# A change to a kernel

A Trainium2 kernel in Tile for eight cores. Each change is traced through the code before it is run; then its result is given, and at the end why.

## The inputs

From the reference program:

~~~python
D_MODEL = 1024
BATCH = 1
SEQ = 256
DEPTH = 4
GRID_W = 64
CTX_LEN = 256
N_MIXERS = 3
N_ATTN_LAYERS = (DEPTH + 2) // N_MIXERS
N_POOL_LAYERS = (DEPTH + 1) // N_MIXERS
N_RET_LAYERS = DEPTH // N_MIXERS
ATTN_HEADS = 16
ATTN_KV_HEADS = 4
ATTN_GROUP = ATTN_HEADS // ATTN_KV_HEADS
HEAD_DIM = D_MODEL // ATTN_HEADS
WINDOW = 128
ATTN_BLOCK = 128
ROPE_BASE = 10000.0
NEG_INF = -1e30
POOL_WINDOWS = (2, 4, 8, 16)
POOL_GROUPS = len(POOL_WINDOWS)
POOL_GROUP_DIM = D_MODEL // POOL_GROUPS
RET_HEADS = 4
RET_DK = D_MODEL // RET_HEADS
RET_DV = 2 * RET_DK
RET_CHUNK = 128
RET_BWD_OFFSET = 0.5
FFN_HIDDEN = ((8 * D_MODEL + 3 * 256 - 1) // (3 * 256)) * 256
NORM_EPS = 1e-6
kernel_name = 'hybrid_interleaved_dit_block'
_drawn_inputs = setup_float32
def setup_float32(seed: int = 0) -> dict:
    key = jax.random.key(0)
    ks = jax.random.split(key, 20)
    def nrm(k, shape, scale):
        return jax.random.normal(k, shape, jnp.float32) * scale
    qkv_cols = (ATTN_HEADS + 2 * ATTN_KV_HEADS) * HEAD_DIM
    ret_cols = 2 * RET_HEADS * RET_DK + 3 * RET_HEADS * RET_DV
    return {
        'x': nrm(ks[0], (BATCH, SEQ, D_MODEL), 1.0),
        'c': nrm(ks[1], (BATCH, D_MODEL), 1.0),
        'ctx': nrm(ks[2], (BATCH, CTX_LEN, D_MODEL), 1.0),
        'c_ctx': nrm(ks[3], (D_MODEL,), 1.0),
        'ada_w': nrm(ks[4], (DEPTH, D_MODEL, 6 * D_MODEL), 0.5 * D_MODEL ** -0.5),
        'ada_b': nrm(ks[5], (DEPTH, 6 * D_MODEL), 0.02),
        'norm_mix': 1.0 + nrm(ks[6], (DEPTH, D_MODEL), 0.1),
        'norm_ffn': 1.0 + nrm(ks[7], (DEPTH, D_MODEL), 0.1),
        'attn_w_qkv': nrm(ks[8], (N_ATTN_LAYERS, D_MODEL, qkv_cols), D_MODEL ** -0.5),
        'attn_w_o': nrm(ks[9], (N_ATTN_LAYERS, ATTN_HEADS * HEAD_DIM, D_MODEL), (ATTN_HEADS * HEAD_DIM) ** -0.5),
        'attn_q_norm': 1.0 + nrm(ks[10], (N_ATTN_LAYERS, HEAD_DIM), 0.1),
        'attn_k_norm': 1.0 + nrm(ks[11], (N_ATTN_LAYERS, HEAD_DIM), 0.1),
        'attn_sink': nrm(ks[12], (N_ATTN_LAYERS, ATTN_HEADS), 1.0),
        'pool_w': nrm(ks[13], (N_POOL_LAYERS, POOL_GROUPS, POOL_GROUP_DIM, POOL_GROUP_DIM), POOL_GROUP_DIM ** -0.5),
        'pool_scale': 1.0 + nrm(ks[14], (N_POOL_LAYERS, D_MODEL), 0.1),
        'ret_w_in': nrm(ks[15], (N_RET_LAYERS, D_MODEL, ret_cols), D_MODEL ** -0.5),
        'ret_w_o': nrm(ks[16], (N_RET_LAYERS, RET_HEADS * RET_DV, D_MODEL), (RET_HEADS * RET_DV) ** -0.5),
        'ffn_w_gate': nrm(ks[17], (DEPTH, D_MODEL, FFN_HIDDEN), D_MODEL ** -0.5),
        'ffn_w_up': nrm(ks[18], (DEPTH, D_MODEL, FFN_HIDDEN), D_MODEL ** -0.5),
        'ffn_w_down': nrm(ks[19], (DEPTH, FFN_HIDDEN, D_MODEL), FFN_HIDDEN ** -0.5),
    }
def setup_float32(seed=0):
    import zlib
    import numpy as np
    out = dict(_drawn_inputs(seed))
    spreads = {}
    factors = {'attn_q_norm': 8.0, 'attn_k_norm': 8.0, 'attn_sink': 8.0}
    for name, (base, spread) in spreads.items():
        noise = np.random.default_rng([zlib.crc32(name.encode()), seed]).standard_normal(out[name].shape)
        drawn = base * np.exp(spread * noise) if base else spread * noise
        out[name] = jnp.asarray(drawn.astype(out[name].dtype))
    for name, factor in factors.items():
        out[name] = (out[name] * factor).astype(out[name].dtype)
    return out
def setup_inputs():
    return {k: jnp.asarray(v).astype(jnp.bfloat16) for k, v in setup_float32(0).items()}
~~~

## The kernel

This version passes the check below. Parts that the changes do not touch are left out, as marked.

~~~python
import math
import numpy as np
import ml_dtypes
import concourse.bass as bass
import concourse.tile as tile
from concourse import mybir
BF = mybir.dt.bfloat16
F32 = mybir.dt.float32
I32 = mybir.dt.int32
AF = mybir.ActivationFunctionType
ALU = mybir.AluOpType
AX = mybir.AxisListType
ALL = [list(range(8))]
CORES = ("core_a", "core_b", "hbm")
LAT, CTX = 0, 1
# ... lines 16 to 22 stand in the diff
        "x": (None, CORES, None),
        "ctx": (None, CORES, None),
        "ada_w": (None, None, CORES),
# ... lines 26 to 34 left out
def _tables():
    bf = ml_dtypes.bfloat16
    t = {}
    ident = np.eye(128, dtype=np.float32)
# ... lines 39 to 52 left out
    for h in range(4):
# ... lines 54 to 59 left out
        bc = np.exp((256 - d) * lb)
# ... lines 61 to 77 left out
def kernel(tc, ins, outs):
# ... lines 79 to 83 left out
    with contextlib.ExitStack() as st:
        W = st.enter_context(tc.sbuf_pool(name="weights", bufs=1))
# ... lines 86 to 94 stand in the diff
        queue = []
        def pump(budget, after=None):
            while queue and budget > 0:
                size, issue = queue.pop(0)
                budget -= size
                d = issue()
                if after is not None:
                    tc.add_manual_dep(
                        d.ins,
                        after.ins.name,
                        mybir.DependencyInfo(mybir.DependencyClass.Sync, mybir.DependencyReason.DATA),
                        reason="pace weight loads",
                    )
        def pump_until(key):
            while key not in loaded:
                assert queue
                queue.pop(0)[1]()
        loaded = set()
        def load(size, out, in_, done=None):
# ... lines 114 to 124 left out
        ident = cb[:, 0:128]
        nc.scalar.dma_start(out=rows1[16:40, :], in_=ins["ada_b"][:, :].rearrange("l (m f) -> (l m) f", f=128))
        lazy = {}
        def tile_of(key, make):
            def get():
                if key not in lazy:
                    lazy[key] = make()
# ... lines 132 to 144 stand in the diff
        tokx = SC.tile([64, 1024], BF, name="tokx", tag="scr")
        nc.scalar.dma_start(out=tokx[0:32, :], in_=ins["x"][0])
        nc.scalar.dma_start(out=tokx[32:64, :], in_=ins["ctx"][0])
# ... lines 148 to 151 left out
        wqkv, wo, g3raw, sink = {}, {}, {}, {}
        def load_attn(a):
            wqkv[a] = W.tile([128, 8, 256], BF, name=f"wqkv{a}")
            src = ins["attn_w_qkv"]
            g3raw[a] = W.tile([128, 2, 64], BF, name=f"g3raw{a}")
# ... lines 157 to 166 left out
            wo[a] = W.tile([128, 1024], BF, name=f"wo{a}")
            load(262144, lambda: wo[a][:], ins["attn_w_o"][a], ("attn", a))
        wg, wu, wd = {}, {}, {}
        def load_ffn(l):
            wg[l] = tile_of(("wg", l), lambda: W.tile([128, 8, HID], BF, name=f"wg{l}", tag=f"wg{l % 2}"))
# ... lines 172 to 182 stand in the diff
                    2048 * n,
                    lambda c=c, n=n: wd[l]()[0:n, c, :],
                    ins["ffn_w_down"][l, o : o + n, :],
                    ("ffn", l) if c == 2 else None,
# ... lines 187 to 205 left out
        wr = W.tile([128, 8, 1280], BF, name="wr", tag="wr")
# ... lines 207 to 227 left out
        wro = W.tile([128, 2, 1024], BF, name="wro")
# ... lines 229 to 234 left out
        nc.vector.memset(ones[:], 1.0)
        def bc(ap, n):
# ... lines 237 to 254 stand in the diff
            if flip[0]:
                if scale is None:
                    nc.scalar.copy(out, in_)
# ... lines 258 to 264 left out
        def gather(dst, src):
            sem = cc.sems[next(turn)]
            inc = cc.remote_dma_broadcast_einops(dst, src, remote_sem=sem, repeat="R p f -> S p R f")
            cc.wait_inc(sem, inc, acquire=[dst])
        def alltoall(dst, src):
            sem = cc.sems[next(turn)]
            inc = cc.remote_dma_broadcast_einops(dst, src, remote_sem=sem, rearrange="R p S f -> S p R f")
            cc.wait_inc(sem, inc, acquire=[dst])
        hbuf = [A1.tile([128, 8, 512], BF, name=f"h{s}") for s in range(2)]
        rbuf = [A1.tile([128, 8, 256], BF, name=f"rv{s}") for s in range(2)]
        hpbuf = [A1.tile([128, 8, 64], BF, name=f"hpr{s}") for s in range(2)]
        yrbuf = [A1.tile([128, 8, 32], BF, name=f"yr{s}") for s in range(2)]
        srbuf = [A1.tile([128, 8, 4], F32, name=f"sr{s}") for s in range(2)]
# ... lines 278 to 283 stand in the diff
        nc.vector.tensor_copy(cols1[:], tp1[:, 0:40])
        th0 = W.tile([128, 16], F32, name="th0")
        nc.scalar.activation(th0[:], cols1[:, 0:16], AF.Tanh, scale=0.5)
# ... lines 287 to 293 stand in the diff
            nc.tensor.transpose(tpx[:, 64 * k : 64 * k + 64], tokx[:, 128 * k : 128 * k + 128], ident[0:64, 0:64])
        for s in range(2):
            t = W.tile([128, 8, 32], F32, name=f"xr{s}")
            nc.vector.tensor_copy(t[:], tpx[:, 0:512].rearrange("p (k s t) -> p s k t", k=8, s=2)[:, s])
            xr.append(t)
        tp2 = PT.tile([128, 1024], BF, name="tp")
# ... lines 300 to 302 left out
        ada, amod = {}, {}
        def conditioning(l):
            pump_until(("ada", l))
            ps = PS.tile([128, 512], F32, name="sm")
            v = ps[:, 0:12].rearrange("p (m s) -> p m s", s=2)
# ... lines 308 to 314 stand in the diff
                snd[:].rearrange("p (m s) -> p m s", s=2), v, bc(cols1[:, 16 + 6 * l : 22 + 6 * l], 2), ALU.add
            )
            a = adabuf[l]
            gather(a[:], snd[:])
            ada[l] = a[:].rearrange("p r (m s) -> p (r m) s", s=2)
            am = W.tile([128, 2, 8, 2], F32, name=f"amod{l}")
            for w, part in ((0, 1), (1, 4)):
                nc.vector.scalar_tensor_tensor(
                    am[:, w],
                    ada[l][:, 8 * part : 8 * part + 8, :],
                    1.0,
                    bc(gains[:, 32 * w + 8 * l : 32 * w + 8 * l + 8], 2),
                    ALU.add,
                    ALU.mult,
                )
            amod[l] = am
# ... lines 331 to 349 stand in the diff
            if split:
                hf = SC.tile([128, 8, 32], F32, name="hf", tag="scr")
                nc.vector.tensor_tensor(hf[:], xn[:], sh, ALU.add)
                nc.scalar.copy(hv[:, 0], hf[:])
                nc.vector.tensor_tensor(hv[:, 1], hf[:], hv[:, 0], ALU.subtract)
            else:
                nc.vector.tensor_tensor(hv[:, 0], xn[:], sh, ALU.add)
# ... lines 357 to 375 stand in the diff
                            start=c == 0,
                            stop=c == n - 1,
                        )
                for i in range(2):
                    m = 2 * mp + i
                    evac(
                        yv[:, :, m, :],
# ... lines 383 to 417 stand in the diff
                for j in range(3):
                    nc.gpsimd.tensor_tensor(C[:, b, j, :], rope[:, 0, b, :], g3[:, j, :], ALU.mult)
                    nc.gpsimd.tensor_tensor(S[:, b, j, 0:32], rope[:, 1, b, 0:32], g3[:, j, 32:64], ALU.mult)
                    nc.gpsimd.tensor_tensor(S[:, b, j, 32:64], rope[:, 1, b, 32:64], g3[:, j, 0:32], ALU.mult)
            snk = W.tile([128, 2], F32, name=f"snk{a}")
# ... lines 423 to 445 stand in the diff
            sq = SC.tile([128, 2, 3, 64], F32, name="qsq", tag="scr")
            nc.scalar.activation(sq[:, :, j0:3, :], src, AF.Square)
            ms = A2.tile([128, 2, 3], F32, name="qms")
# ... lines 449 to 453 left out
            xn = SC.tile([128, 2, 3, 64], F32, name="qxn", tag="scr")
            nc.vector.tensor_tensor(xn[:, :, j0:3], src, bc(rs[:, :, j0:3], 64), ALU.mult)
            qf = SC.tile([128, 2, 3, 64], F32, name="qf", tag="scr")
# ... lines 457 to 460 left out
            else:
                t1 = SC.tile([128, 2, 3, 64], F32, name="qt1", tag="scr")
                t2 = SC.tile([128, 2, 3, 64], F32, name="qt2", tag="scr")
                nc.gpsimd.tensor_tensor(t1[:], xn[:], C[:], ALU.mult)
# ... lines 465 to 500 stand in the diff
            mx = A2.tile([128, 4], F32, name="mx")
# ... lines 502 to 508 stand in the diff
                        for z, k in enumerate(kT[h]):
                            nc.tensor.matmul(
# ... lines 511 to 516 left out
                        if masked:
                            o = 128 * (1 - b)
                            nc.tensor.matmul(
                                p[:, o : o + 128], lhsT=ident, rhs=cb[:, 128 + 128 * b : 256 + 128 * b], start=False, stop=True
# ... lines 521 to 552 stand in the diff
                        lhsT=keys[c // 2][1][:, c % 2, :],
                        rhs=pT[:, 128 * c : 128 * c + 128],
# ... lines 555 to 567 stand in the diff
                    sh.rearrange("p (g k) t -> p g k t", k=2),
                    ALU.add,
# ... lines 570 to 575 stand in the diff
                for k in range(2):
                    nc.tensor.matmul(
# ... lines 578 to 580 left out
                        start=k == 0,
                        stop=k == 1,
# ... lines 583 to 588 stand in the diff
            y = A1.tile([128, 8, 32], BF, name=f"y{s}")
# ... lines 590 to 608 stand in the diff
                    nc.scalar.copy(t[:], pv)
                else:
                    t1 = SC.tile([128, 2, 256], F32, name="rt1", tag="scr")
                    t2 = SC.tile([128, 2, 256], F32, name="rt2", tag="scr")
                    nc.vector.tensor_tensor(t1[:], pv, rrope[:, 0:1, :].to_broadcast([128, 2, 256]), ALU.mult)
                    nc.vector.tensor_tensor(t2[:], pv, rrope[:, 1:2, :].to_broadcast([128, 2, 256]), ALU.mult)
                    nc.gpsimd.tensor_tensor(t[:, 0], t1[:, 0], t2[:, 1], ALU.subtract)
# ... lines 616 to 665 stand in the diff
                        nc.tensor.matmul(
                            py[:, 256 * d : 256 * d + 256],
# ... lines 668 to 673 left out
                for d in range(2):
                    nc.scalar.activation(
                        junk[:, 256 * d : 256 * d + 256],
                        py[:, 256 * d : 256 * d + 256],
# ... lines 678 to 744 stand in the diff
        for q in range(4):
# ... lines 746 to 751 left out
        of = rbuf[CTX]
        gather(of[:], ob[:])
        for q in range(4):
            eng = nc.sync if q % 2 else nc.scalar
# ... lines 756 to 759 left out
~~~

## The check

Each version is built for the chip and then run in the instruction-level simulator with its race detector on. The run must end, and the outputs must be finite and agree with the reference within bounds. A version can fail by a data race, a semaphore race, a deadlock, NaN or inf, wrong values, a read of memory that it has not written, or a refusal by the build. The simulator fills memory that was never written with NaN and refuses most reads of bytes that still belong to an earlier tile. Tile gives a tile its slot at its first write; tiles of one tag take their slots in the order in which the code first writes them, while other ready work may be reordered; a deadlock over slots is found when the kernel is built.

## Change 1, to the kernel above

~~~diff
--- before.py
+++ after.py
@@ -16,7 +16,7 @@
 EPS = 1e-6
 HID = 352
 NSEM = 36
-PACE = 1100000
+PIECE = 200000
 CH = [(0, 128), (128, 128), (256, 96)]
 def input_shard_spec():
     return {
@@ -86,9 +86,9 @@
         A1 = st.enter_context(tc.sbuf_pool(name="acts", bufs=1))
         A2 = st.enter_context(tc.sbuf_pool(name="acts2", bufs=2))
         SC = st.enter_context(tc.sbuf_pool(name="scratch", bufs=6))
-        PB = st.enter_context(tc.psum_pool(name="pbig", bufs=5))
+        PB = st.enter_context(tc.psum_pool(name="pbig", bufs=4))
         PS = st.enter_context(tc.psum_pool(name="psmall", bufs=2))
-        PT = st.enter_context(tc.psum_pool(name="ptr", bufs=1))
+        PT = st.enter_context(tc.psum_pool(name="ptr", bufs=2))
         def bank(dtype=F32):
             t = PB.tile([128, 512], F32, name="bank")
             return t
@@ -132,13 +132,13 @@
                 return lazy[key]
             return get
         def load_ada(l):
-            t = tile_of(("ada", l), lambda: A2.tile([128, 8, 768], BF, name="adaw"))
-            for q in range(4):
+            t = tile_of(("ada", l), lambda: A1.tile([128, 8, 768], BF, name="adaw"))
+            for q in range(8):
                 load(
-                    393216,
-                    lambda q=q: t()[:, 2 * q : 2 * q + 2, :],
-                    ins["ada_w"][l, 256 * q : 256 * q + 256, :].rearrange("(k p) n -> p k n", p=128),
-                    ("ada", l) if q == 3 else None,
+                    196608,
+                    lambda q=q: t()[:, q, :],
+                    ins["ada_w"][l, 128 * q : 128 * q + 128, :],
+                    ("ada", l) if q == 7 else None,
                 )
         load_ada(0)
         pump(10**9)
@@ -172,11 +172,11 @@
             wu[l] = tile_of(("wu", l), lambda: W.tile([128, 8, HID], BF, name=f"wu{l}", tag=f"wu{l % 2}"))
             wd[l] = tile_of(("wd", l), lambda: W.tile([128, 3, 1024], BF, name=f"wd{l}", tag=f"wd{l % 2}"))
             for w, src in ((wg, "ffn_w_gate"), (wu, "ffn_w_up")):
-                for q in range(2):
+                for q in range(4):
                     load(
-                        360448,
-                        lambda w=w, q=q: w[l]()[:, 4 * q : 4 * q + 4, :],
-                        ins[src][l, 512 * q : 512 * q + 512, :].rearrange("(k p) n -> p k n", p=128),
+                        180224,
+                        lambda w=w, q=q: w[l]()[:, 2 * q : 2 * q + 2, :],
+                        ins[src][l, 256 * q : 256 * q + 256, :].rearrange("(k p) n -> p k n", p=128),
                     )
             for c, (o, n) in enumerate(CH):
                 load(
@@ -237,18 +237,18 @@
             return ap.unsqueeze(len(ap.shape)).to_broadcast(list(ap.shape) + [n])
         def rsqrt(ms, shape, name):
             u = A2.tile(shape, I32, name=name + "_u")
-            nc.vector.tensor_scalar(u[:], ms[:].bitcast(I32), 1, None, ALU.logical_shift_right)
-            nc.vector.tensor_scalar(u[:], u[:], -1.0, float(0x5F3759DF), ALU.mult, ALU.add)
+            nc.vector.tensor_scalar(u[:], ms[:].bitcast(I32), -0.5, float(0x5F3759DF), ALU.mult, ALU.add)
             y = u[:].bitcast(F32)
-            for it in range(2):
-                a = A2.tile(shape, F32, name=f"{name}_a{it}")
-                nc.vector.tensor_tensor(a[:], y, y, ALU.mult)
-                b = A2.tile(shape, F32, name=f"{name}_b{it}")
-                nc.vector.scalar_tensor_tensor(b[:], a[:], -0.5, ms[:], ALU.mult, ALU.mult)
-                z = A2.tile(shape, F32, name=f"{name}_z{it}")
-                nc.vector.scalar_tensor_tensor(z[:], b[:], 1.5, y, ALU.add, ALU.mult)
-                y = z[:]
+            a = A2.tile(shape, F32, name=f"{name}_a")
+            nc.vector.tensor_tensor(a[:], y, y, ALU.mult)
+            e = A2.tile(shape, F32, name=f"{name}_e")
+            nc.vector.tensor_tensor(e[:], a[:], ms[:], ALU.mult)
+            q = A2.tile(shape, F32, name=f"{name}_q")
+            nc.vector.scalar_tensor_tensor(q[:], e[:], -10.0 / 3.0, e[:], ALU.add, ALU.mult)
+            z = A2.tile(shape, F32, name=f"{name}_z")
+            nc.vector.scalar_tensor_tensor(z[:], q[:], 5.0, y, ALU.add, ALU.mult)
             return z
+        RS = 0.375
         flip = [0]
         def evac(out, in_, scale=None):
             flip[0] ^= 1
@@ -278,6 +278,7 @@
         adabuf = [W.tile([128, 8, 12], F32, name=f"ada{l}") for l in range(4)]
         everything = [*hbuf, *rbuf, *hpbuf, *yrbuf, *srbuf, *adabuf]
         cc = st.enter_context(tc.collective(replica_groups=ALL, shared_outs=[t[:] for t in everything], sems=NSEM))
+        st.enter_context(tc.manual_schedule(engines={mybir.EngineType.PE}))
         tp1 = PT.tile([128, 1024], BF, name="tp")
         nc.tensor.transpose(tp1[:, 0:40], rows1[:, :], ident[0:40, 0:40])
         cols1 = W.tile([128, 40], F32, name="cols1")
@@ -287,7 +288,9 @@
         cnd = W.tile([128, 16], F32, name="cnd")
         nc.vector.scalar_tensor_tensor(cnd[:], th0[:], 1.0, cols1[:, 0:16], ALU.add, ALU.mult)
         cond = W.tile([128, 8, 2], BF, name="cond")
-        nc.vector.tensor_scalar(cond[:].rearrange("p k s -> p s k"), cnd[:].rearrange("p (s k) -> p s k", s=2), 0.5, None, ALU.mult)
+        nc.vector.tensor_scalar(
+            cond[:].rearrange("p k s -> p s k"), cnd[:].rearrange("p (s k) -> p s k", s=2), 0.5, None, ALU.mult
+        )
         xr = []
         tpx = PT.tile([128, 1024], BF, name="tp")
         for k in range(8):
@@ -308,7 +311,11 @@
             for m in range(6):
                 for k in range(8):
                     nc.tensor.matmul(
-                        v[:, m, :], lhsT=lazy[("ada", l)][:, k, 128 * m : 128 * m + 128], rhs=cond[:, k, :], start=k == 0, stop=k == 7
+                        v[:, m, :],
+                        lhsT=lazy[("ada", l)][:, k, 128 * m : 128 * m + 128],
+                        rhs=cond[:, k, :],
+                        start=k == 0,
+                        stop=k == 7,
                     )
             snd = W.tile([128, 12], F32, name=f"adas{l}")
             nc.vector.tensor_tensor(
@@ -331,19 +338,22 @@
         def norm(s, l, w):
             sq = SC.tile([128, 8, 32], BF, name=f"sq{s}", tag="scr")
             nc.scalar.activation(sq[:], xr[s][:], AF.Square)
+            yield ("need", ("ada", l))
+            xa = SC.tile([128, 8, 32], F32, name=f"xa{s}", tag="scr")
+            nc.vector.scalar_tensor_tensor(xa[:], xr[s][:], RS, bc(amod[l][:, w, :, s], 32), ALU.mult, ALU.mult)
+            yield ("wait", 800)
             ps = PS.tile([128, 512], F32, name="sm")
             for k in range(8):
                 nc.tensor.matmul(ps[:, 0:32], lhsT=ones[:], rhs=sq[:, k, :], start=k == 0, stop=k == 7)
+            yield 300
             ms = A2.tile([128, 32], F32, name=f"ms{s}")
             nc.vector.tensor_scalar(ms[:], ps[:, 0:32], 1.0 / 1024, EPS, ALU.mult, ALU.add)
             rstd = rsqrt(ms, [128, 32], f"n{s}")
-            xa = SC.tile([128, 8, 32], F32, name=f"xa{s}", tag="scr")
-            nc.vector.tensor_tensor(xa[:], xr[s][:], bc(amod[l][:, w, :, s], 32), ALU.mult)
             xn = SC.tile([128, 8, 32], F32, name=f"xn{s}", tag="scr")
             nc.vector.tensor_tensor(xn[:], xa[:], rstd[:].unsqueeze(1).to_broadcast([128, 8, 32]), ALU.mult)
             return xn, bc(ada[l][:, 24 * w : 24 * w + 8, s], 32)
         def norm_gather(s, l, w, split=False):
-            xn, sh = norm(s, l, w)
+            xn, sh = yield from norm(s, l, w)
             z = 2 if split else 1
             hs = A1.tile([128, 512], BF, name=f"hs{s}")
             hv = hs[:, 0 : 256 * z].rearrange("p (t k z) -> p z k t", k=8, z=z)
@@ -357,19 +367,18 @@
             h = hbuf[s][:].rearrange("p r f -> p (r f)")[:, 0 : 2048 * z]
             gather(h.rearrange("p (r f) -> p r f", r=8), hs[:, 0 : 256 * z])
             v = h.rearrange("p (r t k z) -> p z k (r t)", r=8, k=8, z=z)
+            yield ("wait", 6500 if split else 4800)
             return (v[:, 0], v[:, 1]) if split else v[:, 0]
-        def mm(out, lhsT, h, k, start, stop):
-            nc.tensor.matmul(out, lhsT=lhsT, rhs=h[:, k, :], start=start, stop=stop)
         def reduce_out(s, l, part, weights, rhs):
             n = len(rhs)
             ys = A1.tile([128, 8, 256], BF, name=f"ys{s}")
             yv = ys[:].rearrange("p r (m t) -> p r m t", m=8)
             for mp in range(4):
-                b = bank()
+                b = PB.tile([128, 512], F32, name="bank")
                 for i in range(2):
                     m = 2 * mp + i
                     for c in range(n):
-                        nc.tensor.matmul(
+                        d = nc.tensor.matmul(
                             b[:, 256 * i : 256 * i + 256],
                             lhsT=weights[c][:, 128 * m : 128 * m + 128],
                             rhs=rhs[c],
@@ -383,35 +392,55 @@
                         b[:, 256 * i : 256 * i + 256].rearrange("p (r t) -> p r t", r=8),
                         ada[l][:, 8 * part + m, s : s + 1],
                     )
+                pump(PIECE if n > 1 else 1, d)
+                yield 220 * n
             rv = rbuf[s]
             alltoall(rv[:], ys[:])
+            yield "urgent"
+            yield ("wait", 3300)
             ps = PS.tile([128, 512], F32, name="sm")
             for r in range(8):
-                d = nc.tensor.matmul(ps[:, 0:256], lhsT=ident, rhs=rv[:, r, :], start=r == 0, stop=r == 7)
-            pump(PACE, d)
+                nc.tensor.matmul(ps[:, 0:256], lhsT=ident, rhs=rv[:, r, :], start=r == 0, stop=r == 7)
+            yield 900
             xv = xr[s][:].rearrange("p k t -> p (k t)")
             nc.vector.tensor_tensor(xv, ps[:, 0:256], xv, ALU.add)
+            yield ("wait", 600)
         def ffn(s, l, h):
+            pump_until(("ffn", l))
+            yield "bulk"
             act = A1.tile([128, 3, 256], BF, name=f"act{s}")
             for c, (o, n) in enumerate(CH):
-                b = bank()
+                b = PB.tile([128, 512], F32, name="bank")
                 for i, w in enumerate((wg[l](), wu[l]())):
                     for k in range(8):
-                        mm(b[0:n, 256 * i : 256 * i + 256], w[:, k, o : o + n], h, k, k == 0, k == 7)
-                th = SC.tile([128, 256], F32, name="th", tag="scr")
-                nc.scalar.activation(th[0:n], b[0:n, 0:256], AF.Tanh, scale=0.5)
-                t2 = SC.tile([128, 256], F32, name="t2", tag="scr")
-                nc.vector.scalar_tensor_tensor(t2[0:n], th[0:n], 1.0, b[0:n, 0:256], ALU.add, ALU.mult)
+                        d = nc.tensor.matmul(
+                            b[0:n, 256 * i : 256 * i + 256],
+                            lhsT=w[:, k, o : o + n],
+                            rhs=h[:, k, :],
+                            start=k == 0,
+                            stop=k == 7,
+                        )
+                    pump(PIECE, d)
+                    if i == 0:
+                        th = SC.tile([128, 256], F32, name="th", tag="scr")
+                        nc.scalar.activation(th[0:n], b[0:n, 0:256], AF.Tanh, scale=0.5)
+                        t2 = SC.tile([128, 256], F32, name="t2", tag="scr")
+                        nc.vector.scalar_tensor_tensor(t2[0:n], th[0:n], 1.0, b[0:n, 0:256], ALU.add, ALU.mult)
+                    yield 880
                 nc.vector.scalar_tensor_tensor(act[0:n, c, :], t2[0:n], 0.5, b[0:n, 256:512], ALU.mult, ALU.mult)
-            reduce_out(
-                s, l, 5, [wd[l]()[0:n, c, :] for c, (o, n) in enumerate(CH)], [act[0:n, c, :] for c, (o, n) in enumerate(CH)]
+            yield from reduce_out(
+                s,
+                l,
+                5,
+                [wd[l]()[0:n, c, :] for c, (o, n) in enumerate(CH)],
+                [act[0:n, c, :] for c, (o, n) in enumerate(CH)],
             )
         ropes = {}
         def attn_tables(a):
             g3 = W.tile([128, 3, 64], F32, name=f"g3{a}")
             for j in range(2):
-                nc.gpsimd.tensor_scalar(g3[:, j, :], g3raw[a][:, 0, :], 0.125, 0.0, ALU.mult, ALU.add)
-            nc.gpsimd.tensor_copy(g3[:, 2, :], g3raw[a][:, 1, :])
+                nc.gpsimd.tensor_scalar(g3[:, j, :], g3raw[a][:, 0, :], 0.125 * RS, 0.0, ALU.mult, ALU.add)
+            nc.gpsimd.tensor_scalar(g3[:, 2, :], g3raw[a][:, 1, :], RS, 0.0, ALU.mult, ALU.add)
             C = W.tile([128, 2, 3, 64], F32, name=f"ropeC{a}", tag="ropeC")
             S = W.tile([128, 2, 3, 64], F32, name=f"ropeS{a}", tag="ropeS")
             for b in range(2):
@@ -423,23 +452,26 @@
             nc.gpsimd.tensor_copy(snk[:], sink[a][:])
             ropes[a] = (g3, C, S, snk)
         def qkv(s, a, h, kv_only=False):
+            yield "bulk"
             g3, C, S, _ = ropes[a]
             split = isinstance(h, tuple)
             j0 = 2 if kv_only else 0
             off = 128 if kv_only else 0
-            pv = bank()
+            pv = PB.tile([128, 512], F32, name="bank")
             pvv = pv[:].rearrange("p (b n) -> p b n", b=2)
             for b in range(2):
                 for z, hz in enumerate(h if split else (h,)):
                     end = 192 if z else 256
                     for k in range(8):
-                        nc.tensor.matmul(
+                        d = nc.tensor.matmul(
                             pv[:, 256 * b + off : 256 * b + end],
                             lhsT=hz[:, k, 128 * b : 128 * b + 128],
                             rhs=wqkv[a][:, k, off:end],
                             start=k == 0 and z == 0,
                             stop=k == 7 and (z == 1 or not split),
                         )
+                    pump(PIECE, d)
+                    yield 880
             v = A1.tile([128, 2, 64], BF, name=f"v{s}")
             nc.scalar.copy(v[:], pvv[:, :, 192:256])
             src = pvv[:, :, off:192].rearrange("p b (j d) -> p b j d", d=64)
@@ -465,36 +497,40 @@
                 nc.vector.tensor_tensor(t2[:, :, :, 0:32], xn[:, :, :, 32:64], S[:, :, :, 0:32], ALU.mult)
                 nc.vector.tensor_tensor(t2[:, :, :, 32:64], xn[:, :, :, 0:32], S[:, :, :, 32:64], ALU.mult)
                 nc.vector.tensor_tensor(qf[:], t1[:], t2[:], ALU.add)
-            tp = PT.tile([128, 1024], BF, name="tp")
+            qk = A1.tile([128, 2, 4, 128], BF, name=f"qk{s}")
             if split:
-                qk = A1.tile([128, 2, 4, 128], BF, name="qk")
                 nc.scalar.copy(qk[:, :, 0:3, 0:64], qf[:])
                 nc.vector.tensor_tensor(qk[:, :, 0:2, 64:128], qf[:, :, 0:2], qk[:, :, 0:2, 0:64], ALU.subtract)
                 nc.vector.tensor_tensor(qk[:, :, 3, 0:64], qf[:, :, 2], qk[:, :, 2, 0:64], ALU.subtract)
                 nc.vector.tensor_copy(qk[:, :, 2:4, 64:128], qk[:, :, 2:4, 0:64])
-                for b in range(2):
-                    for j in range(4):
-                        nc.tensor.transpose(tp[:, 256 * j + 128 * b : 256 * j + 128 * b + 128], qk[:, b, j, :], ident)
-                kT = A1.tile([128, 2, 256], BF, name=f"kT{s}")
+            else:
+                if not kv_only:
+                    nc.scalar.copy(qk[:, :, 0, :].rearrange("p b (j d) -> p b j d", d=64), qf[:, :, 0:2])
+                for i in range(2):
+                    nc.vector.tensor_copy(qk[:, :, 1, 64 * i : 64 * i + 64], qf[:, :, 2])
+            yield "urgent"
+            yield ("wait", 4500)
+            tp = PT.tile([128, 1024], BF, name="tp")
+            cols = range(4) if split else range(1 if kv_only else 0, 2)
+            for b in range(2):
+                for j in cols:
+                    nc.tensor.transpose(tp[:, 256 * j + 128 * b : 256 * j + 128 * b + 128], qk[:, b, j, :], ident)
+            yield 120 * len(cols)
+            kT = A1.tile([128, 2, 256], BF, name=f"kT{s}")
+            qT = A1.tile([128, 2, 256], BF, name=f"qT{s}")
+            if split:
                 nc.vector.tensor_copy(kT[:].rearrange("p z t -> p (z t)"), tp[:, 512:1024])
-                qT = A1.tile([128, 2, 256], BF, name=f"qT{s}")
                 nc.scalar.copy(qT[:].rearrange("p z t -> p (z t)"), tp[:, 0:512])
-                return [qT[:, h] for h in range(2)], [[kT[:, z] for z in range(2)]] * 2, v
-            qk = A1.tile([128, 2, 4, 128], BF, name="qk")
-            nc.scalar.copy(qk[:, :, 0, 64 * j0 : 128].rearrange("p b (j d) -> p b j d", d=64), qf[:, :, j0:2]) if j0 == 0 else None
-            for i in range(2):
-                nc.vector.tensor_copy(qk[:, :, 1, 64 * i : 64 * i + 64], qf[:, :, 2])
-            for b in range(2):
-                for j in range(1 if kv_only else 0, 2):
-                    nc.tensor.transpose(tp[:, 256 * j + 128 * b : 256 * j + 128 * b + 128], qk[:, b, j, :], ident)
-            kT = A1.tile([128, 2, 256], BF, name=f"kT{s}")
-            nc.vector.tensor_copy(kT[:, 0], tp[:, 256:512])
-            ks = [[kT[64 * h : 64 * h + 64, 0]] for h in range(2)]
-            if kv_only:
-                return None, ks, v
-            qT = A1.tile([128, 2, 256], BF, name=f"qT{s}")
-            nc.scalar.copy(qT[:, 0], tp[:, 0:256])
-            return [qT[64 * h : 64 * h + 64, 0] for h in range(2)], ks, v
+                qs, ks = [qT[:, h] for h in range(2)], [[kT[:, z] for z in range(2)]] * 2
+            else:
+                nc.vector.tensor_copy(kT[:, 0], tp[:, 256:512])
+                ks = [[kT[64 * h : 64 * h + 64, 0]] for h in range(2)]
+                qs = None
+                if not kv_only:
+                    nc.scalar.copy(qT[:, 0], tp[:, 0:256])
+                    qs = [qT[64 * h : 64 * h + 64, 0] for h in range(2)]
+            yield ("wait", 700)
+            return qs, ks, v
         def attend(s, l, a, qT, keys):
             snk = ropes[a][3]
             nk = 256 * len(keys)
@@ -502,7 +538,7 @@
             sc = []
             for h in range(2):
                 for b in range(2):
-                    p = bank()
+                    p = PB.tile([128, 512], F32, name="bank")
                     q = qT[h][:, 128 * b : 128 * b + 128]
                     for i, (kT, _) in enumerate(keys):
                         masked = s == LAT and i == 0
@@ -521,32 +557,39 @@
                             )
                     nc.vector.reduce_max(mx[:, 2 * h + b : 2 * h + b + 1], p[:, 0:nk], axis=AX.X)
                     sc.append(p)
+            yield 900 * len(keys)
             m = A2.tile([128, 2, 2], F32, name="m")
             nc.vector.tensor_tensor(m[:], mx[:].rearrange("p (h b) -> p h b", h=2), bc(snk[:], 2), ALU.max)
             nm = A2.tile([128, 4], F32, name="nm")
             nc.vector.tensor_scalar(nm[:], m[:].rearrange("p h b -> p (h b)"), -1.0, None, ALU.mult)
             ds = A2.tile([128, 4], F32, name="ds")
             nc.vector.tensor_tensor(ds[:].rearrange("p (h b) -> p h b", h=2), bc(snk[:], 2), m[:], ALU.subtract)
-            es = A2.tile([128, 4], F32, name="es")
-            nc.scalar.activation(es[:], ds[:], AF.Exp)
             den = A2.tile([128, 4], F32, name="den")
             rc = A2.tile([128, 4], F32, name="rc")
-            po = bank()
+            po = PS.tile([128, 512], F32, name="sm")
+            pn = []
             for i in range(4):
-                h, b = divmod(i, 2)
-                pr = A1.tile([128, 512], BF, name=f"pr{i}")
+                pr = A1.tile([128, 512], BF, name=f"pr{s}{i}", tag=f"x{s}{i}")
                 nc.scalar.activation(
                     pr[:, 0:nk], sc[i][:, 0:nk], AF.Exp, bias=nm[:, i : i + 1], accum_out=den[:, i : i + 1]
                 )
+                if i == 0:
+                    es = A2.tile([128, 4], F32, name="es")
+                    nc.scalar.activation(es[:], ds[:], AF.Exp)
                 nc.vector.tensor_tensor(den[:, i : i + 1], den[:, i : i + 1], es[:, i : i + 1], ALU.add)
                 nc.vector.reciprocal(rc[:, i : i + 1], den[:, i : i + 1])
-                pn = SC.tile([128, 512], BF, name="pn", tag="scr")
-                nc.vector.tensor_scalar(pn[:, 0:nk], pr[:, 0:nk], rc[:, i : i + 1], None, ALU.mult)
+                nc.vector.tensor_scalar(pr[:, 0:nk], pr[:, 0:nk], rc[:, i : i + 1], None, ALU.mult)
+                pn.append(pr)
+            yield ("wait", 3400 if nk > 256 else 2400)
+            for i in range(4):
+                h, b = divmod(i, 2)
                 tp = PT.tile([128, 1024], BF, name="tp")
                 for c in range(nk // 128):
-                    nc.tensor.transpose(tp[:, 128 * c : 128 * c + 128], pn[:, 128 * c : 128 * c + 128], ident)
+                    nc.tensor.transpose(tp[:, 128 * c : 128 * c + 128], pn[i][:, 128 * c : 128 * c + 128], ident)
                 pT = SC.tile([128, 512], BF, name="pT", tag="scr")
                 evac(pT[:, 0:nk], tp[:, 0:nk])
+                yield 60 * nk // 128
+                yield ("wait", 600)
                 for c in range(nk // 128):
                     nc.tensor.matmul(
                         po[64 * h : 64 * h + 64, 128 * b : 128 * b + 128],
@@ -555,13 +598,15 @@
                         start=c == 0,
                         stop=c == nk // 128 - 1,
                     )
+                yield 60 * nk // 128
             oT = A1.tile([128, 256], BF, name=f"oT{s}")
             nc.vector.tensor_copy(oT[:], po[:, 0:256])
-            reduce_out(s, l, 2, [wo[a][:, :]], [oT[:]])
+            yield ("wait", 500)
+            yield from reduce_out(s, l, 2, [wo[a][:, :]], [oT[:]])
         def pool(s, l):
-            xn, sh = norm(s, l, 0)
+            xn, sh = yield from norm(s, l, 0)
             hs = A1.tile([128, 4, 2, 64], BF, name=f"hp{s}")
-            for d, eng in ((0, nc.vector), (1, nc.gpsimd)):
+            for d, eng in ((0, nc.vector), (1, nc.vector)):
                 eng.tensor_tensor(
                     hs[:, :, d, :].rearrange("p g (t k) -> p g k t", k=2),
                     xn[:].rearrange("p (g k) t -> p g k t", k=2),
@@ -570,6 +615,7 @@
                 )
             hp = hpbuf[s]
             alltoall(hp[:], hs[:].rearrange("p g d f -> p (g d) f"))
+            yield ("wait", 4500)
             hv = hp[:].rearrange("p r (t k) -> p k (r t)", k=2)
             pu = PS.tile([128, 512], F32, name="sm")
             for b in range(2):
@@ -583,6 +629,8 @@
                     )
             u = A1.tile([128, 2, 128], BF, name=f"u{s}")
             nc.scalar.copy(u[:], pu[:, 0:256].rearrange("p (b n) -> p b n", b=2))
+            yield 250
+            yield ("wait", 500)
             py = PS.tile([128, 512], F32, name="sm")
             for b in range(2):
                 nc.tensor.matmul(py[:, 0:256], lhsT=u[:, b, :], rhs=bandt[:, b, :], start=b == 0, stop=b == 1)
@@ -590,19 +638,30 @@
             nc.vector.tensor_tensor(y[:].rearrange("p r t -> p (r t)"), py[:, 0:256], icnt[:], ALU.mult)
             yr = yrbuf[s]
             alltoall(yr[:], y[:])
+            yield 250
             gp = A2.tile([128, 8], F32, name=f"gp{s}")
             nc.vector.tensor_tensor(gp[:], ada[l][:, 16:24, s], gains[:, 64:72], ALU.mult)
+            yield ("wait", 2200)
             t = SC.tile([128, 8, 32], F32, name=f"yt{s}", tag="scr")
             nc.vector.tensor_tensor(t[:], yr[:], bc(gp[:], 32), ALU.mult)
             nc.vector.tensor_tensor(xr[s][:], xr[s][:], t[:], ALU.add)
         def ret_project(s, h):
+            yield "bulk"
             qk = []
             for j in range(2):
-                p = bank()
+                p = PB.tile([128, 512], F32, name="bank")
                 for c in range(2):
                     o = 256 * j + 128 * c
                     for k in range(8):
-                        mm(p[:, 256 * c : 256 * c + 256], wr[:, k, o : o + 128], h, k, k == 0, k == 7)
+                        d = nc.tensor.matmul(
+                            p[:, 256 * c : 256 * c + 256],
+                            lhsT=wr[:, k, o : o + 128],
+                            rhs=h[:, k, :],
+                            start=k == 0,
+                            stop=k == 7,
+                        )
+                    pump(PIECE, d)
+                    yield 880
                 t = A1.tile([128, 2, 256], BF, name=f"rqk{s}{j}")
                 pv = p[:].rearrange("p (c t) -> p c t", c=2)
                 if s == CTX:
@@ -616,50 +675,59 @@
                     nc.gpsimd.tensor_tensor(t[:, 1], t1[:, 1], t2[:, 0], ALU.add)
                 qk.append(t)
             v = A1.tile([128, 2, 256], BF, name=f"rv_{s}")
-            pv = bank()
+            pv = PB.tile([128, 512], F32, name="bank")
             for b in range(2):
                 for k in range(8):
-                    nc.tensor.matmul(
+                    d = nc.tensor.matmul(
                         pv[:, 256 * b : 256 * b + 256],
                         lhsT=h[:, k, 128 * b : 128 * b + 128],
                         rhs=wr[:, k, 512:768],
                         start=k == 0,
                         stop=k == 7,
                     )
+                pump(PIECE, d)
+                yield 880
             nc.scalar.copy(v[:], pv[:].rearrange("p (b n) -> p b n", b=2))
-            return qk[0], qk[1], v
-        def ret_mix(s, l, h, qT, keys):
+            sgs = []
+            for b in range(2):
+                pg = PB.tile([128, 512], F32, name="bank")
+                for k in range(8):
+                    d = nc.tensor.matmul(
+                        pg[:], lhsT=h[:, k, 128 * b : 128 * b + 128], rhs=wr[:, k, 768:1280], start=k == 0, stop=k == 7
+                    )
+                pump(2 * PIECE, d)
+                th = SC.tile([128, 512], F32, name="rth", tag="scr")
+                nc.scalar.activation(th[:], pg[:], AF.Tanh, scale=0.5)
+                sg = A1.tile([128, 512], BF, name=f"rsg{s}{b}")
+                nc.vector.scalar_tensor_tensor(sg[:], th[:], 1.0, pg[:], ALU.add, ALU.mult)
+                sgs.append(sg)
+                yield 1740
+            return qk[0], qk[1], v, sgs
+        def ret_mix(s, l, qT, sgs, keys):
             ps = {0: [], 1: []}
             own = {(0, 0): (0, 0, 256), (0, 1): (256, 128, 128), (1, 0): (384, 0, 128), (1, 1): (512, 0, 256)}
             for src, (kT, v) in reversed(list(enumerate(keys))):
-                p = bank()
-                p2 = bank()
-                for kb, t in ((0, p), (1, p2)):
+                for kb in range(2):
+                    t = PB.tile([128, 512], F32, name="bank")
                     for c in range(2):
                         nc.tensor.matmul(
                             t[:, 0:256], lhsT=kT[:, c, 128 * kb : 128 * kb + 128], rhs=qT[:, c, :], start=c == 0, stop=c == 1
                         )
+                    ww = A1.tile([128, 2, 256], BF, name=f"rw{s}{src}{kb}", tag=f"x{s}{2 * src + kb}")
                     for d in range(2):
                         if src == 0:
                             off, q0, n = own[(d, kb)]
                         else:
                             off, q0, n = 768 + 512 * d + 256 * kb, 0, 256
-                        w = A1.tile([128, 256], BF, name=f"rw{src}{kb}{d}")
+                        w = ww[:, d, :]
                         nc.vector.tensor_tensor(w[:, 0:n], t[:, q0 : q0 + n], decay[:, off : off + n], ALU.mult)
                         ps[d].append((v[:, kb, :], w, q0, n))
+                    yield 220
+            yield ("wait", 900)
             st4 = A2.tile([128, 4], F32, name=f"st{s}")
             am = []
             for b in range(2):
-                pg = bank()
-                for k in range(8):
-                    nc.tensor.matmul(
-                        pg[:], lhsT=h[:, k, 128 * b : 128 * b + 128], rhs=wr[:, k, 768:1280], start=k == 0, stop=k == 7
-                    )
-                th = SC.tile([128, 512], F32, name="rth", tag="scr")
-                nc.scalar.activation(th[:], pg[:], AF.Tanh, scale=0.5)
-                sg = A1.tile([128, 512], BF, name="rsg")
-                nc.vector.scalar_tensor_tensor(sg[:], th[:], 1.0, pg[:], ALU.add, ALU.mult)
-                py = bank()
+                py = PB.tile([128, 512], F32, name="bank")
                 for d in range(2):
                     use = [e for e in ps[d] if e[2] <= 128 * b < e[2] + e[3]]
                     for i, (vv, w, q0, n) in enumerate(use):
@@ -678,67 +746,127 @@
                         AF.Square,
                         accum_out=st4[:, 2 * b + d : 2 * b + d + 1],
                     )
-                a = A1.tile([128, 512], F32, name=f"ra{b}")
-                nc.vector.tensor_tensor(a[:], py[:], sg[:], ALU.mult)
+                a = A1.tile([128, 512], BF, name=f"ra{s}{b}")
+                nc.vector.tensor_tensor(a[:], py[:], sgs[b][:], ALU.mult)
                 am.append(a)
+                yield 800
             sr = srbuf[s]
             gather(sr[:], st4[:])
+            yield "urgent"
+            yield ("wait", 2500)
             sp = A2.tile([128, 8, 4], F32, name="sp")
             nc.vector.tensor_tensor(sp[:], sr[:], bc(pairs[:], 4), ALU.mult)
             ms = A2.tile([128, 4], F32, name="rms")
             nc.vector.reduce_sum(ms[:], sp[:].rearrange("p r f -> p f r"), axis=AX.X)
-            nc.vector.tensor_scalar(ms[:], ms[:], 4.0 / 512, 4.0 * EPS, ALU.mult, ALU.add)
+            k2 = 4.0 * (8.0 / 3.0) ** 2
+            nc.vector.tensor_scalar(ms[:], ms[:], k2 / 512, k2 * EPS, ALU.mult, ALU.add)
             rs = rsqrt(ms, [128, 4], "r")
             tp = PT.tile([128, 1024], BF, name="tp")
+            zs = []
             for b in range(2):
                 z1 = SC.tile([128, 256], F32, name="z1", tag="scr")
                 nc.vector.tensor_scalar(z1[:], am[b][:, 0:256], rs[:, 2 * b : 2 * b + 1], None, ALU.mult)
-                z = SC.tile([128, 256], BF, name="z", tag="scr")
+                z = A2.tile([128, 256], BF, name="z")
                 nc.vector.scalar_tensor_tensor(z[:], am[b][:, 256:512], rs[:, 2 * b + 1 : 2 * b + 2], z1[:], ALU.mult, ALU.add)
+                zs.append(z)
+            yield ("wait", 3200)
+            for b in range(2):
                 for c in range(2):
-                    nc.tensor.transpose(tp[:, 256 * c + 128 * b : 256 * c + 128 * b + 128], z[:, 128 * c : 128 * c + 128], ident)
+                    nc.tensor.transpose(
+                        tp[:, 256 * c + 128 * b : 256 * c + 128 * b + 128], zs[b][:, 128 * c : 128 * c + 128], ident
+                    )
             zT = A1.tile([128, 2, 256], BF, name=f"zT{s}")
             nc.scalar.copy(zT[:], tp[:, 0:512].rearrange("p (c t) -> p c t", c=2))
-            reduce_out(s, l, 2, [wro[:, c, :] for c in range(2)], [zT[:, c, :] for c in range(2)])
+            yield 250
+            yield ("wait", 600)
+            yield from reduce_out(s, l, 2, [wro[:, c, :] for c in range(2)], [zT[:, c, :] for c in range(2)])
+        kv = {}
+        def stream(s):
+            for l in range(4):
+                last = l == 3
+                kind = l % 3
+                if kind == 0:
+                    a = l // 3
+                    h = yield from norm_gather(s, l, 0, split=not last)
+                    yield ("need", ("tables", a))
+                    q, k, v = yield from qkv(s, a, h, kv_only=last and s == CTX)
+                    kv[l, s] = (k, v)
+                    done.add(("kv", l, s))
+                    if s == CTX:
+                        if last:
+                            return
+                        yield from attend(s, l, a, q, [kv[l, s]])
+                    else:
+                        yield ("need", ("kv", l, CTX))
+                        yield from attend(s, l, a, q, [kv[l, LAT], kv[l, CTX]])
+                elif kind == 1:
+                    pump_until("pool")
+                    yield from pool(s, l)
+                else:
+                    h = yield from norm_gather(s, l, 0)
+                    pump_until("ret")
+                    q, k, v, sg = yield from ret_project(s, h)
+                    kv[l, s] = (k, v)
+                    done.add(("kv", l, s))
+                    if s == LAT:
+                        yield ("need", ("kv", l, CTX))
+                    yield from ret_mix(s, l, q, sg, [kv[l, LAT], kv[l, CTX]] if s == LAT else [kv[l, CTX]])
+                done.add(("mixed", l, s))
+                h = yield from norm_gather(s, l, 1)
+                yield from ffn(s, l, h)
+                done.add(("out", l, s))
+        def conditions():
+            yield "idle"
+            for l in range(1, 4):
+                yield ("need", ("mixed", l - 1, CTX))
+                conditioning(l)
+                yield 1400
+                yield ("wait", 3000)
+                done.add(("ada", l))
+                if l == 3:
+                    yield ("need", ("mixed", 2, LAT))
+                    pump_until(("attn", 1))
+                    attn_tables(1)
+                    done.add(("tables", 1))
         conditioning(0)
         pump_until(("attn", 0))
         attn_tables(0)
-        for l in range(4):
-            last = l == 3
-            kind = l % 3
-            if kind == 0:
-                a = l // 3
-                pump_until(("attn", a))
-                hc = norm_gather(CTX, l, 0, split=not last)
-                hl = norm_gather(LAT, l, 0, split=not last)
-                qc, kc, vc = qkv(CTX, a, hc, kv_only=last)
-                ql, kl, vl = qkv(LAT, a, hl)
-                if not last:
-                    attend(CTX, l, a, qc, [(kc, vc)])
-                attend(LAT, l, a, ql, [(kl, vl), (kc, vc)])
-            elif kind == 1:
-                pump_until("pool")
-                pool(CTX, l)
-                pool(LAT, l)
-            else:
-                pump_until("ret")
-                hc = norm_gather(CTX, l, 0)
-                hl = norm_gather(LAT, l, 0)
-                qc, kc, vc = ret_project(CTX, hc)
-                ret_mix(CTX, l, hc, qc, [(kc, vc)])
-                ql, kl, vl = ret_project(LAT, hl)
-                ret_mix(LAT, l, hl, ql, [(kl, vl), (kc, vc)])
-            pump_until(("ffn", l))
-            if l < 3:
-                conditioning(l + 1)
-                if l == 2:
-                    pump_until(("attn", 1))
-                    attn_tables(1)
-            if not last:
-                hc = norm_gather(CTX, l, 1)
-                ffn(CTX, l, hc)
-            hl = norm_gather(LAT, l, 1)
-            ffn(LAT, l, hl)
+        done = {("ada", 0), ("tables", 0)}
+        RANK = {"urgent": 0, "bulk": 1, "idle": 2}
+        runs = [
+            dict(gen=stream(CTX), rank=0, ready=0, need=None, last=0),
+            dict(gen=stream(LAT), rank=0, ready=0, need=None, last=0),
+            dict(gen=conditions(), rank=2, ready=0, need=None, last=0),
+        ]
+        now, tick = 0, 0
+        while runs:
+            live = [r for r in runs if r["need"] is None or r["need"] in done]
+            able = [r for r in live if r["ready"] <= now]
+            if not able:
+                now = min(r["ready"] for r in live)
+                continue
+            r = min(able, key=lambda r: (r["rank"], -r["last"]))
+            tick += 1
+            r["last"], r["need"] = tick, None
+            while True:
+                try:
+                    y = next(r["gen"])
+                except StopIteration:
+                    runs.remove(r)
+                    break
+                if isinstance(y, str):
+                    r["rank"] = RANK[y]
+                    continue
+                if isinstance(y, tuple) and y[0] == "wait":
+                    r["ready"] = now + y[1]
+                elif isinstance(y, tuple):
+                    if y[1] in done:
+                        continue
+                    r["need"] = y[1]
+                else:
+                    now += y
+                    r["ready"] = now
+                break
         xb = A1.tile([128, 8, 32], BF, name="xb")
         nc.vector.tensor_copy(xb[:], xr[LAT][:])
         pt = PT.tile([128, 1024], BF, name="tp")
~~~

### Trace

1. Hunks in order.
   - Head: `PACE` becomes `PIECE`.
   - Pools: `PB` 5 to 4, `PT` 1 to 2, `PS` stays 2.
   - Loads: `adaw` moves from `A2` to `A1` in eight pieces; gate and up go in four pieces.
   - `rsqrt`: one cubic step, with factor `RS` folded elsewhere.
   - PE gets `manual_schedule`. `norm`, `norm_gather`, `reduce_out`, `ffn`, `qkv`, `attend`, `pool`, `ret_project` and `ret_mix` become generators.
   - Tiles: `qk{s}`, `pr{s}{i}` and `rw…` under tag `x{s}{i}`, `rsg{s}{b}`, `ra{s}{b}` in bf16, `z` in `A2`, `po` in `PS`.
   - The layer loop becomes a Python scheduler over two streams and `conditions()`.

2. PSUM space. Each tile is 2 KiB per partition, one bank: [128,512] fp32 or [128,1024] bf16. 4 + 2 + 2 = 8, which is all eight banks and no more.

3. SBUF. `adaw` is 8*768*2 = 12288 bytes and loses one buffer. Added: `qk` 2048, `pr` 4096, `rsg` 3072, `z` 1024. Removed: eight `rw` of 512 = 4096. `ra` goes from 2*2048 to 4*1024, equal. The total shrinks.

4. `rsqrt` values. `-0.5*i + 0x5F3759DF` is the usual seed without the shift, computed in fp32 (the Trainium skill's VectorE page gives fp32 internals), so the integer rounds by tens of units out of about 1e9: harmless. With e = y*y*ms, z = y*(e*e - 10e/3 + 5), which at e = 1 is 8/3 of y. A seed error of 3.4% leaves about 1e-4. The factor 8/3 must be cancelled everywhere. `norm`: `xa` carries `RS` = 3/8. q and k: `g3` rows carry `0.125 * RS` and `RS`, and C and S are built from `g3`. Retention: `k2 = 4*(8/3)**2` gives 8/3 * 3/16 = 1/2, the old factor against the doubled gate. All three known uses agree.

5. Does fixed PE order deadlock on `PB`? `attend` writes four banks with no yield, and their release needs all four maxima. An open bank of the other stream with later matmuls would block the fourth. Such banks exist across `yield 880` in `ffn`, `qkv` and `ret_project`. The schedule must be run.
   - t=0: CTX then LAT reach `("wait", 800)`; `conditions` parks on `("mixed",0,CTX)`.
   - t=800: the key `-r["last"]` picks LAT; its 300 ends at 1100 and it sleeps until 7600. CTX ends at 1400 and sleeps until 7900.
   - t=7600: LAT starts `qkv` as bulk, one piece, to 8480. CTX then runs four pieces to 12000 and sleeps until 16500. LAT runs its last three pieces to 14640, traces the readers of `pv`, and sleeps until 19140.
   - t=16500: CTX transposes to 16980, waits to 17680, then writes four score banks. LAT has no half-filled bank.
   - t=20320: LAT writes its four. CTX's exponentials were traced at 18580, so its banks free without a later PE instruction.

6. Layer 3 attention. LAT needs `("kv",3,CTX)`, after which CTX returns in the same step, so no other stream can hold a bank. The question closes there too. Elsewhere at most two banks stay open, under four.

7. `PS`. `po` stays open across yields. CTX's last `po` matmul comes near 25360, while LAT's first comes after 25520 + 240 + 600. Even an overlap needs a third user, and `conditions` is held by `("mixed",0,CTX)`. The other `sm` tiles end their matmuls before yielding, and their readers are not on PE.

8. `PT`. Every `tp` receives all its transposes before a yield; readers follow on VectorE or ScalarE. Two slots suffice.

9. Tag `scr`, six slots. Held across a PE-dependent yield: `sq` and `xa` in `norm`, `t2` in `ffn`, `pT` in `attend`. The largest transient is `qxn`, `qt1`, `qt2`, three, with `qf` able to follow `qxn`. With two held by the other stream that is five, below six.

10. `z` in `A2`, bufs=2, shared by both streams. CTX fills both and waits 3200; if LAT's `z` were traced and its transposes placed ahead of CTX's, PE would hang. The closest case has LAT waiting for CTX's kv at T: CTX's `py` blocks end near T+2940 and LAT's near T+4540, so `z` is traced at 5440 and 7040, transposes at 8640 and 10240. CTX comes first, and conditioning cannot intrude before the CTX mix is done.

11. Tag `x{s}{i}`: per stream, `pr` and `rw` are both 1024 bytes and sequential by layer. CTX's `kT1` and `v1` are read by LAT in layer 0 and rewritten in layer 3, but CTX there needs `("tables",1)`, set after `("mixed",2,LAT)`.

12. `adaw` with one buffer: the write for l+1 waits for `conditioning(l)`, which does not read l+1. Queue order stands in left-out lines. Since ready work may pass a blocked load, no printed line forms a cycle.

13. Banks in `ffn`: `th` and `t2` read columns 0:256 while matmuls write 256:512 of one bank. The Trainium skill's PSUM page makes that a collision if simultaneous; Tile orders any same-bank pair of two engines within a tensor. `start=True` clears bits only, and the first half is finished.

14. Semaphores: ada 4; `norm_gather` 6 + 7; `reduce_out` 5 + 7; pool 4; `sr` 2; final 1. The sum is 36 = `NSEM`, unchanged.

15. Scheduler ends: `min` over an empty `live` needs all parked. CTX waits on ada, set by `conditions`, which waits on mixes already done or runnable. LAT waits on CTX kv. No cycle. `done`, `kv`, `amod` and `ropes` are filled before use. The pool halves move to VectorE, legal there. For kv-only, `qk` column 1 gets both halves and only it is transposed.

16. Forecast: the riskiest new access is the four-bank burst in `attend` with `PB` at 4. It closes by the simulated times: `pv` of LAT is complete at 14640, before CTX's burst at 17680. Values cancel exactly, space fits, and semaphores match. Remaining doubt lies in left-out load order and the manual PE schedule. A pass is expected.

Verdict before the run: it passes the check (chance of passing: 84 in 100).

### Result

The version passed the check.

## Why change 1 passed

A near version deadlocked:

~~~text
concourse.bass_interp.DeadlockException: Deadlock detected!
Tile rsg0_1893 (needed by I-1894, InstTensorScalarPtr from kernel.py::702) is waiting for a slot of tag 'rsg0' (without tag= or offset=, a tile's tag is its name) of pool 'acts' (bufs=1); all of that tag's slots are held by rsg0_1827.
Tile rsg1_1906 (needed by I-1907, InstTensorScalarPtr from kernel.py::702) is waiting for a slot of tag 'rsg1' (without tag= or offset=, a tile's tag is its name) of pool 'acts' (bufs=1); all of that tag's slots are held by rsg1_1840.
[cut]
~~~

From that version to this one (the hunks that bear on the fault; 6 others are left out):

~~~diff
--- before.py
+++ after.py
@@ -699,5 +699,5 @@
                 th = SC.tile([128, 512], F32, name="rth", tag="scr")
                 nc.scalar.activation(th[:], pg[:], AF.Tanh, scale=0.5)
-                sg = A1.tile([128, 512], BF, name=f"rsg{b}")
+                sg = A1.tile([128, 512], BF, name=f"rsg{s}{b}")
                 nc.vector.scalar_tensor_tensor(sg[:], th[:], 1.0, pg[:], ALU.add, ALU.mult)
                 sgs.append(sg)
~~~

Both streams run `ret_project` in layer 2 and fill `sg` long before `ret_mix` reads it in `nc.vector.tensor_tensor(a[:], py[:], sgs[b][:], ALU.mult)`. PE order is fixed by `manual_schedule`, so a slot's release may depend on matmuls placed later. `name=f"rsg{s}{b}"` gives each stream its own slots in `A1` (bufs=1), so neither gate write waits for the other stream.

In the near version the name was `rsg{b}`. Its message shows `rsg0_1893` waiting behind `rsg0_1827`, and `rsg1_1906` behind `rsg1_1840`. It does not name the streams.

Likely LAT filled both first and parked on `("need", ("kv", l, CTX))`. CTX's two `pg` banks then could not be drained. With those two held, undrained banks fill `PB`'s four, while LAT's releasing `py` matmuls stand later in PE order.

The deciding rule, behind the held slots that the message shows: a tag's slot is reused only after the holder's last access, here its last reader. The earlier kernel also used one name, `rsg`, but computed the gate inside `ret_mix` beside its `py`, and finished CTX's `ret_mix` before LAT's `ret_project`.

On a chip. No chip run of this version is shown, and a pass in the simulator leaves that open.

The trace in hindsight. The forecast was right, but no step closed the real risk. Step 3 counts `rsg` as 3072 added bytes and never asks who holds its slot; step 10 asks that question only of `z`. Step 16 calls the attention burst "the riskiest new access"; the near run deadlocked on the `rsg` slots.

Step 15's "The pool halves move to VectorE" is false: only `d=1` moved, since `d=0` was already `nc.vector`.

The times of steps 5, 7 and 10, the scales of step 4 and the 36 semaphores of step 14 recount correctly. Step 12 rests on left-out load lines and an assumed ability to pass a blocked load; the pass settles that this build finds no cycle there.

To carry over. When per-stream generators are interleaved under a fixed PE order, check each single-slot tile that is written before a yield and read after it: its name or tag must separate the streams, or its release must not need a later PE instruction that the waiting stream can block, by held PSUM banks or by its own PE instructions placed ahead.
